# A change to a kernel

A Trainium2 kernel in Tile. Each change is traced through the code before it is run; then its result is given, and at the end why.

## The inputs

From the reference program:

~~~python
D_MODEL = 1024
BATCH = 1
SEQ = 256
DEPTH = 1
DA_HEAD_DIM = 128
DA_HEADS = D_MODEL // (2 * DA_HEAD_DIM)
SW_HEAD_DIM = 64
SW_HEADS = D_MODEL // SW_HEAD_DIM
SW_KV_HEADS = SW_HEADS // 8
WINDOW = 128
Q_BLOCK = 128
N_EXPERTS = 32
TOP_K = 4
D_FF = D_MODEL
SWIGLU_LIMIT = 7.0
SWIGLU_ALPHA = 1.702
MOE_BLOCK = 256
LN_EPS = 1e-5
DEEPNORM_ALPHA = (2.0 * DEPTH) ** 0.25
DEEPNORM_BETA = (8.0 * DEPTH) ** -0.25
NEG_INF = -1e30
DA_QK_COLS = DA_HEADS * 2 * DA_HEAD_DIM
DA_V_COLS = DA_HEADS * 2 * DA_HEAD_DIM
SW_Q_COLS = SW_HEADS * SW_HEAD_DIM
SW_KV_COLS = SW_KV_HEADS * SW_HEAD_DIM
D_IN = 2 * DA_QK_COLS + DA_V_COLS + SW_Q_COLS + 2 * SW_KV_COLS + 2 * D_MODEL
kernel_name = 'hybrid_diffattn_swa_moe_deepnorm'
_drawn_inputs = setup_inputs
def setup_inputs(seed: int = 0) -> dict:
    key = jax.random.key(seed)
    ks = jax.random.split(key, 14)
    f32 = jnp.float32
    x = jax.random.normal(ks[0], (BATCH, SEQ, D_MODEL), f32)
    col_scale = jnp.concatenate([
        jnp.ones((2 * DA_QK_COLS,), f32),
        jnp.full((DA_V_COLS,), DEEPNORM_BETA, f32),
        jnp.ones((SW_Q_COLS + SW_KV_COLS,), f32),
        jnp.full((SW_KV_COLS,), DEEPNORM_BETA, f32),
        jnp.ones((2 * D_MODEL,), f32)])
    w_in = jax.random.normal(ks[1], (DEPTH, D_MODEL, D_IN), f32) * (D_MODEL ** -0.5) * col_scale
    w_o = jax.random.normal(ks[2], (DEPTH, D_MODEL, D_MODEL), f32) * (D_MODEL ** -0.5) * DEEPNORM_BETA
    lambda_qk = jax.random.normal(ks[3], (DEPTH, 4, DA_HEAD_DIM), f32) * 0.1
    subln_g = 1.0 + 0.02 * jax.random.normal(ks[4], (DEPTH, 2 * DA_HEAD_DIM), f32)
    sinks = 0.5 * jax.random.normal(ks[5], (DEPTH, SW_HEADS), f32)
    ln_g = 1.0 + 0.02 * jax.random.normal(ks[6], (DEPTH, 2, D_MODEL), f32)
    ln_b = 0.02 * jax.random.normal(ks[7], (DEPTH, 2, D_MODEL), f32)
    w_router = jax.random.normal(ks[8], (DEPTH, D_MODEL, N_EXPERTS), f32) * (D_MODEL ** -0.5)
    b_router = 0.01 * jax.random.normal(ks[9], (DEPTH, N_EXPERTS), f32)
    w_up = jax.random.normal(ks[10], (DEPTH, N_EXPERTS, D_MODEL, 2 * D_FF), f32) * (D_MODEL ** -0.5) * DEEPNORM_BETA
    b_up = 0.01 * jax.random.normal(ks[11], (DEPTH, N_EXPERTS, 2 * D_FF), f32)
    w_down = jax.random.normal(ks[12], (DEPTH, N_EXPERTS, D_FF, D_MODEL), f32) * (D_FF ** -0.5) * DEEPNORM_BETA
    b_down = 0.01 * jax.random.normal(ks[13], (DEPTH, N_EXPERTS, D_MODEL), f32)
    return {'x': x, 'w_in': w_in, 'w_o': w_o, 'lambda_qk': lambda_qk, 'subln_g': subln_g,
            'sinks': sinks, 'ln_g': ln_g, 'ln_b': ln_b, 'w_router': w_router, 'b_router': b_router,
            'w_up': w_up, 'b_up': b_up, 'w_down': w_down, 'b_down': b_down}
def setup_inputs(seed=0):
    import zlib
    import numpy as np
    out = dict(_drawn_inputs(seed))
    spreads = {}
    factors = {'subln_g': 22.805, 'sinks': 37.13, 'b_router': 7.803, 'b_up': 26.671, 'b_down': 8.0}
    for name, (base, spread) in spreads.items():
        noise = np.random.default_rng([zlib.crc32(name.encode()), seed]).standard_normal(out[name].shape)
        drawn = base * np.exp(spread * noise) if base else spread * noise
        out[name] = jnp.asarray(drawn.astype(out[name].dtype))
    for name, factor in factors.items():
        out[name] = (out[name] * factor).astype(out[name].dtype)
    return out
~~~

## The kernel

This version passes the check below. Parts that the changes do not touch are left out, as marked.

~~~python
import math
from contextlib import ExitStack
import concourse.bass as bass
import concourse.tile as tile
from concourse import mybir
from concourse._compat import with_exitstack
from concourse.masks import make_identity
F32 = mybir.dt.float32
F32R = mybir.dt.float32r
BF = mybir.dt.bfloat16
I32 = mybir.dt.int32
U32 = mybir.dt.uint32
AF = mybir.ActivationFunctionType
OP = mybir.AluOpType
AX = mybir.AxisListType
PSUM = bass.MemoryType.PSUM
# ... lines 17 to 20 left out
NOT_HERE = 1000.0
def _rows(src, p, offset, row, n):
    return bass.AP(tensor=src.tensor, offset=src.offset + offset, ap=[[row, p], [1, n]])
@with_exitstack
def tile_hybrid(ctx, tc, x, w_in, w_o, lambda_qk, subln_g, sinks, ln_g, ln_b,
                w_router, b_router, w_up, b_up, w_down, b_down, out):
    nc = tc.nc
    D = 1024
    NE = 32
    S = 64
    Q = 32
    NX = (256 - S) // Q
    keep = ctx.enter_context(tc.tile_pool(name="keep", bufs=1, side="left"))
    slots_a = ctx.enter_context(tc.tile_pool(name="slots_a", bufs=1, side="left"))
    ctx.enter_context(tc.manual_schedule())
    def pool(stack, name, side="right", **kw):
        return stack.enter_context(tc.tile_pool(name=name, bufs=1, side=side, reuse_waits="tile", **kw))
    ident = keep.tile([128, 128], F32, name="ident")
    make_identity(nc, ident)
    iota_s = keep.tile([128, S], F32, name="iota_s")
    nc.gpsimd.iota(iota_s, pattern=[[1, S]], base=-int(NOT_HERE), channel_multiplier=0,
                   allow_small_or_imprecise_dtypes=True)
    iota_e = keep.tile([128, NE], F32, name="iota_e")
    nc.gpsimd.iota(iota_e, pattern=[[1, NE]], base=0, channel_multiplier=0, allow_small_or_imprecise_dtypes=True)
    mhalf = keep.tile([128, 8], F32, name="mhalf")
    nc.gpsimd.memset(mhalf, -0.5)
    ones = keep.tile([128, 128], BF, name="ones")
    nc.gpsimd.memset(ones, 1.0)
    bits = keep.tile([1, NE], F32, name="bits")
    tri = keep.tile([128, 128], BF, name="tri")
    hs = keep.tile([128, 2, 3, 8, 128], BF, name="hs")
    rankp = keep.tile([128, 2, NE], F32, name="rankp")
    gmat = keep.tile([128, 2, NE], F32, name="gmat")
    over = keep.tile([1, 5], I32, name="over")
    extra = keep.tile([1, NE], I32, name="extra")
    top = keep.tile([128, 2, 8], F32, name="top")
    idx = keep.tile([128, 2, 8], U32, name="idx")
# ... lines 58 to 63 stand in the diff
    first = [slots_a.tile([128, 8, D], F32, name=f"w{k}") for k in range(3)]
    ring = [first[1], None, first[2], first[0], None]
    def load(k, parts=None, n=None):
        e, i = divmod(k, 3)
        if e >= NE:
            return
        n = n or (4 if k > 3 * NE - 8 else 2)
        c = 8192 // n
        src = (w_up, e * D * 2048 + i * 8192, 16384) if i < 2 else (w_down, e * D * D, 8192)
        for part in parts or range(n):
            if k == 3 * NE - 1:
                ch, jh = divmod(part, 2)
                cs = slice(ch * 512, (ch + 1) * 512)
                nc.sync.dma_start(out=ring[k % 5][:, 4 * jh:4 * jh + 4, cs],
                                  in_=w_down[0, e].rearrange("(p j) c -> p j c", j=8)[:, 4 * jh:4 * jh + 4, cs])
            else:
                nc.sync.dma_start(out=ring[k % 5].rearrange("p j c -> p (j c)")[:, part * c:(part + 1) * c],
                                  in_=_rows(src[0], 128, src[1] + part * c, src[2], c))
    def weights(e):
        u = [ring[(3 * e + i) % 5].rearrange("p (j a) c -> p j (a c)", a=2) for i in range(2)]
        return u[0], u[1], ring[(3 * e + 2) % 5]
# ... lines 85 to 88 left out
    pp = hpsum.enter_context(tc.tile_pool(name="pp", bufs=2, side="left", space=PSUM, reuse_waits="tile"))
    ps = sc_x.enter_context(tc.tile_pool(name="ps", bufs=4, side="right", space=PSUM, reuse_waits="tile"))
    xn = wk.tile([128, 2, D], F32, name="xn", tag="bigK")
    for tt in range(2):
        for q in range(2):
            cs = slice(q * 512, (q + 1) * 512)
            nc.sync.dma_start(out=xn[:, tt, cs], in_=x[0, tt * 128:(tt + 1) * 128, cs])
# ... lines 96 to 107 left out
    nc.sync.dma_start(out=lq, in_=_rows(lambda_qk, 128, 0, 0, 512).rearrange("p (a b) -> p a b", a=4))
    sub = wk.tile([128, 256], F32, name="sub")
    nc.sync.dma_start(out=sub, in_=_rows(subln_g, 128, 0, 0, 256))
    sink = wk.tile([128, 16], F32, name="sink")
    nc.sync.dma_start(out=sink, in_=_rows(sinks, 128, 0, 0, 16))
# ... lines 113 to 119 left out
    nc.sync.dma_start(out=br, in_=_rows(b_router, 128, 0, 0, NE))
    fold = hp.tile([128, NE], F32, name="fold")
    dist = wk.tile([128, 256], F32, name="dist")
    nc.gpsimd.iota(dist, pattern=[[-1, 256]], base=128, channel_multiplier=1, allow_small_or_imprecise_dtypes=True)
    far = wa.tile([128, 256], F32, name="far", tag="a", bufs=2)
    distw = wk.tile([128, 256], F32, name="distw")
    nc.vector.tensor_scalar(far, dist, 0.0, BIG, op0=OP.is_lt, op1=OP.mult)
    nc.vector.tensor_scalar(distw, dist, 128.0, BIG, op0=OP.is_ge, op1=OP.mult)
# ... lines 128 to 130 left out
    def cut(src, shape, by):
        hi = hp.tile(shape, F32R, name="hi", bufs=2)
        lo = hp.tile(shape, F32R, name="lo", bufs=2)
        nc.scalar.copy(hi, src)
        by.tensor_sub(lo, src, hi)
        return hi, lo
    def src_of(w, kind, g, by):
        if kind == "t":
            return cut(w[:, :, g * 128:(g + 1) * 128], [128, 8, 128], by)
        ch, jq = g // 4, g % 4
        return cut(w[:, 2 * jq:2 * jq + 2, ch * 512:(ch + 1) * 512], [128, 2, 512], by)
# ... lines 142 to 146 left out
    def add(w, kind, groups, by):
# ... lines 148 to 158 left out
    def proj_n(i, jq, acc):
        hi, lo = made.pop(i)
        for tts in ((0,), (1,)) if jq in (0, 3) else ((0, 1),):
            for n, (a, b) in enumerate(((xh, hi), (xl, hi), (xh, lo))):
                for jj in range(2):
                    j = 2 * jq + jj
                    for tt in tts:
                        nc.tensor.matmul(acc[tt], a[:, j, tt * 128:(tt + 1) * 128], b[:, jj, :],
                                         start=(j == 0 and n == 0), stop=(j == 7 and n == 2))
    at, aT = {}, {}
    def scores_a(h):
        slope = 2.0 ** (-2.0 * (h + 1))
        for qi in (0, 1):
            K = (qi + 1) * 128
            p = ps.tile([128, 2, 256], F32, name="sc")
# ... lines 174 to 177 left out
            nc.vector.scalar_tensor_tensor(s[:, :, :K], dist[:, None, 256 - K:].to_broadcast([128, 2, K]),
                                           -slope, p[:, :, :K], op0=OP.mult, op1=OP.add)
            st = wa.tile([128, 6], F32, name="st", bufs=4)
            nc.vector.tensor_reduce(st[:, 0:2], s[:, :, :K], AX.X, OP.max, negate=True)
            at[h, qi] = (s, st, K)
    def exp_a(h):
        for qi in (0, 1):
            s, st, K = at[h, qi]
# ... lines 186 to 188 left out
    def mix_a(h):
        for qi in (0, 1):
            s, st, K = at[h, qi]
            nc.vector.reciprocal(st[:, 4:6], st[:, 2:4])
            nc.vector.tensor_scalar(s[:, 1, :K], s[:, 1, :K], st[:, 5:6], lam, op0=OP.mult, op1=OP.mult)
            a = wa.tile([128, 256], F32, name="a", bufs=2)
            nc.vector.scalar_tensor_tensor(a[:, :K], s[:, 0, :K], st[:, 4:5], s[:, 1, :K],
                                           op0=OP.mult, op1=OP.subtract)
            at[h, qi] = a
    def trans_a(h):
        p = pp.tile([128, 4, 128], F32, name="tr")
        nc.tensor.transpose(p[:, 0, :], at[h, 0][:, :128], ident)
        for k in range(2):
            nc.tensor.transpose(p[:, 1 + k, :], at[h, 1][:, k * 128:(k + 1) * 128], ident)
        aT[h] = wa.tile([128, 3, 128], F32, name="aT", bufs=2)
        nc.scalar.copy(aT[h], p[:, :3, :])
    def out_a(h):
        p = ps.tile([128, 2, 256], F32, name="sc")
        hc = slice(h * 256, (h + 1) * 256)
# ... lines 208 to 210 left out
        nc.scalar.copy(oa[:, :, hc], p)
        for qi in range(2):
            j = wa.tile([128, 256], F32, name="junk")
            nc.vector.scalar_tensor_tensor(j, p[:, qi, :], 1.0, oa[:, qi, hc], op0=OP.mult, op1=OP.mult,
                                           accum_out=ss[:, qi, h:h + 1])
    def norm_a():
        nc.vector.tensor_scalar(ss, ss, 1.0 / 256.0, EPS, op0=OP.mult, op1=OP.add)
        nc.gpsimd.tensor_tensor(ss.rearrange("p a b -> p (a b)"), ss.rearrange("p a b -> p (a b)"), mhalf, OP.pow)
    def norm_some(qi, h):
        hc = slice(h * 256, (h + 1) * 256)
        nc.vector.scalar_tensor_tensor(oa[:, qi, hc], oa[:, qi, hc], ss[:, qi, h:h + 1], sub, op0=OP.mult, op1=OP.mult)
# ... lines 222 to 224 left out
    def scores_b(b):
        qi, pr0, npr = batches[b]
        K = (qi + 1) * 128
        sb[b] = wb.tile([128, 2, npr, K], F32, name="sb", bufs=2)
        dd = distw if qi else dist[:, 128:]
        p = [ps.tile([128, npr, K], F32, name="sc") for o in range(2)]
        for i in range(npr):
            pr = pr0 + i
            for o in range(2):
                half = slice(o * 64, (o + 1) * 64)
                nc.tensor.matmul(p[o][:, i, :], qbT[half, pr, qi * 128:(qi + 1) * 128],
                                 kbT[half, pr // 4, :K], start=True, stop=True)
        for i in range(npr):
            for o in range(2):
                nc.vector.scalar_tensor_tensor(sb[b][:, o, i, :], dd, -slope_b[2 * (pr0 + i) + o],
                                               p[o][:, i, :], op0=OP.mult, op1=OP.add)
        sk = sink.rearrange("p (h o) -> p o h", o=2)[:, :, pr0:pr0 + npr]
        st = wb.tile([128, 3, 2, npr], F32, name="stb", bufs=2)
        stb[b] = st
        m, sm, es = st[:, 0], st[:, 1], st[:, 2]
        nc.vector.tensor_reduce(m, sb[b], AX.X, OP.max)
        nc.vector.tensor_max(m, m, sk)
        nc.vector.tensor_sub(es, sk, m)
        nc.vector.tensor_scalar(m, m, -1.0, None, op0=OP.mult)
# ... lines 249 to 256 left out
    def mix_b(b):
# ... lines 258 to 260 left out
        nc.vector.tensor_mul(sb[b], sb[b], sm[:, :, :, None].to_broadcast(list(sb[b].shape)))
    def trans_b(b):
        qi, pr0, npr = batches[b]
        nk = qi + 1
        sbT[b] = wb.tile([128, 2, nk, npr, 128], F32, name="sbT", bufs=2)
        for o in range(2):
            p = pp.tile([128, nk, npr, 128], F32, name="tr")
            for kt in range(nk):
                for i in range(npr):
                    nc.tensor.transpose(p[:, kt, i, :], sb[b][:, o, i, kt * 128:(kt + 1) * 128], ident)
            if o == 0:
                nc.scalar.copy(sbT[b][:, o], p)
            else:
                nc.vector.tensor_copy(sbT[b][:, o], p)
    def out_b(b):
        qi, pr0, npr = batches[b]
        g = pr0 // 4
        p = ps.tile([128, npr, 128], F32, name="sc")
# ... lines 279 to 282 left out
        nc.scalar.copy(mT[:, pr0:pr0 + npr, qi * 128:(qi + 1) * 128], p)
# ... lines 284 to 298 left out
    i_qa = add(w_qa, "t", range(8), nc.vector)
    i_ka = add(w_ka, "t", range(8), nc.vector)
    i_kv = add(w_kv, "t", range(2), nc.vector)
    i_va = add(w_va, "n", range(1), nc.vector)
    add(w_va, "n", range(1, 8), nc.gpsimd)
    cut_bu = []
    for cs in (slice(0, 1024), slice(1024, 2048)):
        cut_bu += [
            lambda cs=cs: nc.scalar.copy(bups[:, cs], bu[:, cs]),
            lambda cs=cs: nc.vector.tensor_sub(bu[:, cs], bu[:, cs], bups[:, cs]),
            lambda cs=cs: [nc.scalar.copy(bups[32 * k:32 * k + 32, cs], bu[32 * k:32 * k + 32, cs]) for k in (1, 2)],
            lambda cs=cs: nc.vector.tensor_sub(bu[64:96, cs], bu[64:96, cs], bups[64:96, cs]),
            lambda cs=cs: nc.scalar.copy(bups[64:96, cs], bu[64:96, cs])]
    ls = wk.tile([128, 2], F32, name="ls")
    lam = wk.tile([128, 1], F32, name="lam")
    more_prep = [
        lambda: nc.vector.tensor_mul(lq[:, 0, :], lq[:, 0, :], lq[:, 1, :]),
        lambda: nc.vector.tensor_mul(lq[:, 1, :], lq[:, 2, :], lq[:, 3, :]),
        lambda: nc.vector.tensor_reduce(ls, lq[:, 0:2, :], AX.X, OP.add),
        lambda: nc.scalar.activation(ls, ls, AF.Exp),
        lambda: nc.vector.scalar_tensor_tensor(lam, ls[:, 0:1], LAM_INIT, ls[:, 1:2], op0=OP.add, op1=OP.subtract),
        lambda: nc.vector.tensor_scalar(sub, sub, 1.0 - LAM_INIT, None, op0=OP.mult),
# ... lines 321 to 323 left out
    for tt in range(2):
        for q in range(2):
            p = pp.tile([128, 4, 128], F32, name="tr")
            for j in range(4):
                nc.tensor.transpose(p[:, j, :], xn[:, tt, (4 * q + j) * 128:(4 * q + j + 1) * 128], ident)
            if tt == q == 1:
                prefetch(0)
            a = (slice(None), slice(4 * q, 4 * q + 4), slice(tt * 128, (tt + 1) * 128))
            nc.scalar.copy(xh[a], p)
# ... lines 333 to 341 left out
    w_qb = first[0]
    load_cols(w_qb, 3072, 1024)
    i_qb = add(w_qb, "t", range(8), nc.gpsimd)
    kaT = wk.tile([128, 8, 256], F32, name="kaT", tag="bigK")
    for g in range(8):
        p = proj_t(i_ka + g)
        nc.scalar.copy(kaT[:, g, :], p)
        prefetch(i_ka + g + 2)
        cut_bu.pop(0)()
        if more_prep:
            more_prep.pop(0)()
    w_ga = first[1]
    load_cols(w_ga, 4352, 1024)
# ... lines 355 to 360 stand in the diff
        nc.gpsimd.memset(bits[:, i:i + 1], float(1 << (i % 16)))
    kbT = wk.tile([128, 2, 256], F32, name="kbT")
    vb = wk.tile([128, 2, 128], F32, name="vb")
    vbT = wa.tile([128, 256], F32, name="vbT", tag="junk")
    p = proj_t(i_kv)
    prefetch(i_va)
    for g in range(2):
        for o in range(2):
            nc.scalar.copy(kbT[o * 64:(o + 1) * 64, g, :], p[g * 64:(g + 1) * 64])
    p = proj_t(i_kv + 1)
    nc.scalar.copy(vbT, p)
    prefetch(i_va + 1)
    def vb_back():
        p = pp.tile([128, 4, 128], F32, name="tr")
        for tt in range(2):
            nc.tensor.transpose(p[:, tt, :], vbT[:, tt * 128:(tt + 1) * 128], ident)
        nc.scalar.copy(vb, p[:, 0:2, :])
        cut_bu.pop(0)()
    at_step(0, vb_back)
    oa = hp.tile([128, 2, D], F32, name="oa", tag="bigO")
    ss = hp.tile([128, 2, 4], F32, name="ss")
    va = wk.tile([128, 2, D], F32, name="va", tag="bigV")
    def natural(i0, step, evac):
        for ch in range(2):
            acc = [pp.tile([128, 512], F32, name="pj") for _ in range(2)]
            for jq in range(4):
                i = i0 + 4 * ch + jq
                proj_n(i, jq, acc)
                if jq == 3:
                    for tt in range(2):
                        evac(tt, slice(ch * 512, (ch + 1) * 512), acc[tt])
                prefetch(i + 2)
                run(step + 4 * ch + jq)
    natural(i_va, 0, lambda tt, cs, p: nc.scalar.copy(va[:, tt, cs], p))
    w_gb = first[2]
    load_cols(w_gb, 5376, 1024)
    i_gb = add(w_gb, "t", range(8), nc.gpsimd)
    qbT = wk.tile([128, 8, 256], F32, name="qbT", tag="bigK")
    mT = hp.tile([128, 8, 256], F32, name="mT", tag="bigM")
    for g in range(8):
# ... lines 401 to 403 left out
        if g == 4:
            wa_x.close()
            wb = pool(wb_x, "wb")
        run(8 + g)
    w_out = first[0].rearrange("p j c -> p (j c)").rearrange("p (a j c) -> p a j c", a=2, j=8)
    for ch in range(2):
        nc.sync.dma_start(out=w_out[:, ch], in_=w_o[0, :, ch * 512:(ch + 1) * 512].rearrange("(j p) c -> p j c", p=128))
    ga = wk.tile([128, 2, D], F32, name="ga", tag="bigV")
    natural(i_ga, 16, lambda tt, cs, p: nc.scalar.copy(ga[:, tt, cs], p))
    load(0)
    gb = {}
    def gate_a(ch):
        cs = slice(ch * 512, (ch + 1) * 512)
        nc.scalar.activation(ga[:, :, cs], ga[:, :, cs], AF.Sigmoid)
        nc.vector.tensor_mul(oa[:, :, cs], oa[:, :, cs], ga[:, :, cs])
    def join(pr):
        p = pp.tile([128, 2, 128], F32, name="tr")
        for tt in range(2):
            nc.tensor.transpose(p[:, tt, :], oa[:, tt, pr * 128:(pr + 1) * 128], ident)
        nc.vector.tensor_mul(mT[:, pr, :], mT[:, pr, :], gb[pr])
        nc.vector.tensor_add(mT[:, pr, :], mT[:, pr, :], p.rearrange("p a b -> p (a b)"))
# ... lines 425 to 440 left out
    ring[1] = pool(ctx, "slot_b1", side="left").tile([128, 8, D], F32, name="w3")
    load(1)
    y_pool = ctx.enter_context(tc.tile_pool(name="y_pool", bufs=1, side="right", space=PSUM, reuse_waits="tile"))
    y = [[y_pool.tile([128, 512], F32, name=f"y{tt}{ch}") for ch in range(2)] for tt in range(2)]
    h_t = hp.tile([128, 2, D], F32, name="h_t", tag="xh")
    for tt in range(2):
        nc.sync.dma_start(out=h_t[:, tt, :], in_=x[0, tt * 128:(tt + 1) * 128, :])
    lngb = hp.tile([128, 2, D], F32, name="lngb", tag="xl")
    nc.sync.dma_start(out=lngb[:, 0, :], in_=_rows(ln_g, 128, 0, 0, D))
    nc.sync.dma_start(out=lngb[:, 1, :], in_=_rows(ln_b, 128, 0, 0, D))
    load(2)
    ident_a = hp.tile([128, 128], F32, name="ident_a")
    nc.gpsimd.tensor_scalar(ident_a, ident, ALPHA, None, op0=OP.mult)
    lg = hp.tile([128, 2, NE], F32, name="lg")
    hereb = hp.tile([128, 2, NE], BF, name="hereb")
# ... lines 456 to 458 left out
    def project(tt, ch, between=None):
        p = pp.tile([128, 512], F32, name="pj")
        for pr in range(8):
            if between:
                between(pr)
            nc.tensor.matmul(p, mT[:, pr, tt * 128:(tt + 1) * 128], w_out[:, ch, pr, :],
                             start=(pr == 0), stop=(pr == 7))
        cs = slice(ch * 512, (ch + 1) * 512)
        nc.vector.scalar_tensor_tensor(h_t[:, tt, cs], h_t[:, tt, cs], ALPHA, p, op0=OP.mult, op1=OP.add)
        nc.vector.bn_stats(hst[:, tt, ch, :], h_t[:, tt, cs])
    def norm_h(tt):
# ... lines 470 to 472 left out
        for ch in range(2):
            cs = slice(ch * 512, (ch + 1) * 512)
            nc.vector.scalar_tensor_tensor(h_t[:, tt, cs], h_t[:, tt, cs], mv[:, 0:1], lngb[:, 0, cs],
                                           op0=OP.subtract, op1=OP.mult)
            nc.vector.scalar_tensor_tensor(h_t[:, tt, cs], h_t[:, tt, cs], mv[:, 2:3], lngb[:, 1, cs],
                                           op0=OP.mult, op1=OP.add)
    rests = {}
    def cut_h(tt, k):
        left = rests.get(tt, h_t[:, tt].rearrange("p (i j) -> p j i", j=8))
        if tt not in rests:
            rests[tt] = hp.tile([128, 8, 128], F32, name="res", tag="hi", bufs=2)
        for jh in range(2):
            js = slice(4 * jh, 4 * jh + 4)
            nc.scalar.copy(hs[:, tt, k, js], left[:, js])
        return left
    def left_h(tt, k, left, jh, by):
        js = slice(4 * jh, 4 * jh + 4)
        by.tensor_sub(rests[tt][:, js], left[:, js], hs[:, tt, k, js])
    def turn_h(tt, q):
        p = pp.tile([128, 4, 128], F32, name="tr")
        for j in range(4):
            nc.tensor.transpose(p[:, j, :], h_t[:, tt, (4 * q + j) * 128:(4 * q + j + 1) * 128], ident)
        (nc.vector.tensor_copy, nc.scalar.copy)[q](hT[:, 4 * q:4 * q + 4, :], p)
    def logits(tt):
        p = pp.tile([128, 512], F32, name="pj")
        for j in range(8):
            g = j % 4
            nc.tensor.matmul(p[g * NE:(g + 1) * NE, :128], wr[:, j, :], hT[:, j, :], start=(j < 4), stop=(j >= 4),
                             tile_position=(0, g * NE))
        nc.vector.tensor_copy(lT, p[:, :128])
    def choose(tt):
# ... lines 504 to 508 left out
        eq = hp.tile([128, 4, NE], F32, name="eq", tag="gbt", bufs=3)
        nc.vector.tensor_tensor(eq, iota_e[:, None, :].to_broadcast([128, 4, NE]),
                                idx[:, tt, 0:4, None].to_broadcast([128, 4, NE]), OP.is_equal)
        with nc.allow_low_precision("sums of four of 0 and 1, at most one of them 1"):
            nc.vector.tensor_reduce(hereb[:, tt], eq.rearrange("p k e -> p e k"), AX.X, OP.add)
    def start_y(tt, chs=(0, 1)):
        for ch in chs:
            nc.tensor.matmul(y[tt][ch], ident_a, h_t[:, tt, ch * 512:(ch + 1) * 512], start=True, stop=False,
                             skip_group_check=True)
    def join_some(pr):
        if 1 <= pr <= 3:
            join(4 + pr)
# ... lines 521 to 523 left out
    project(1, 0, lambda pr: turn_h(0, pr - 6) if pr > 5 else None)
    logits(0)
    load(3, (0,), 2)
    project(1, 1, lambda pr: choose(0) if pr == 2 else None)
    for k in range(2):
        left = cut_h(0, k)
        for jh in range(2):
            left_h(0, k, left, jh, nc.gpsimd)
# ... lines 532 to 538 left out
    left = cut_h(1, 0)
    left_h(1, 0, left, 0, nc.gpsimd)
    logits(1)
    left_h(1, 0, left, 1, nc.vector)
    start_y(1, (1,))
    choose(1)
    left = cut_h(1, 1)
    left_h(1, 1, left, 0, nc.gpsimd)
    left_h(1, 1, left, 1, nc.vector)
    cut_h(1, 2)
    prk = pp.tile([128, 2, NE], F32, name="tr")
    nc.tensor.matmul(prk[:, 0, :], tri, hereb[:, 0, :], start=True, stop=True)
    nc.tensor.matmul(prk[:, 1, :], ones, hereb[:, 0, :], start=True, stop=False)
    nc.tensor.matmul(prk[:, 1, :], tri, hereb[:, 1, :], start=False, stop=True)
    nc.vector.scalar_tensor_tensor(rankp, hereb, -NOT_HERE, prk, op0=OP.mult, op1=OP.add)
    pc = pp.tile([128, 512], F32, name="pj")
    for tt in range(2):
        nc.tensor.matmul(pc[0:1, :NE], ones[:, 0:1], hereb[:, tt, :], start=(tt == 0), stop=(tt == 1))
    nc.vector.tensor_copy(count, pc[0:1, :NE])
    hpsum.close()
    hx.close()
# ... lines 560 to 566 stand in the diff
            nc.vector.tensor_tensor(eq[:, tt], iota_e[:, None, :].to_broadcast([128, 4, NE]),
                                    idx[:, tt, 0:4, None].to_broadcast([128, 4, NE]), OP.is_equal)
        nc.vector.tensor_reduce(gs, gate, AX.X, OP.add)
        nc.vector.reciprocal(gs, gs)
# ... lines 571 to 578 stand in the diff
            nc.vector.tensor_scalar(f if k else c, count, float(S + Q * k), None, op0=OP.is_gt)
            if k < 2:
                nc.vector.tensor_mul(w, f if k else c, bits)
                nc.vector.tensor_reduce(word[:, 2 * k:2 * k + 2], w.rearrange("p (a b) -> p a b", a=2), AX.X, OP.add)
            if k == 0:
                nc.vector.tensor_copy(word[:, 4:5], c[:, 0:1])
            if k == 1:
                nc.vector.tensor_add(word[:, 4:5], word[:, 4:5], word[:, 2:3])
                nc.vector.tensor_add(word[:, 4:5], word[:, 4:5], word[:, 3:4])
                nc.vector.tensor_copy(over, word)
            if k:
                nc.vector.tensor_add(c, c, f)
        nc.vector.tensor_copy(extra, c)
    def add_b_down(bd):
# ... lines 593 to 599 stand in the diff
                nc.tensor.matmul(y[tt][ch], gT[:, tt, :], bd[:NE, ch * 512:(ch + 1) * 512], start=False,
                                 stop=False, skip_group_check=True)
    def place(rk, n, ph=None):
        ph = mp.tile([128, 2, n], BF, name=f"ph{n}") if ph is None else ph
# ... lines 604 to 613 stand in the diff
            for tt in range(2):
                for k in range(3):
                    nc.tensor.matmul(p[:, j, :], hs[:, tt, k, j, :], ph[:, tt, :],
                                     start=(tt == 0 and k == 0), stop=(tt == 1 and k == 2))
# ... lines 618 to 628 stand in the diff
        return pm.tile([128, 128, 2, 2], F32, name=f"h{b}", bufs=1)
    def up(e, n, b, h, xg, u, js):
        G = 128 // n
        def cols16(t, q):
            o = 16 // G * q + 4 * b
            return t.rearrange("p (i r) -> p i r", r=16)[:, :, o:o + 4]
        if js[0] == 0:
            for q in range(G):
                nc.tensor.matmul(h[q * n:(q + 1) * n], sel[:, e:e + 1].to_broadcast([96, n]), cols16(bups, q),
                                 start=True, stop=False, tile_position=(0, q * n))
        for j in js:
# ... lines 640 to 689 stand in the diff
        p = down(d, Q, [actT], p and p[2])
        for o in range(4):
            (nc.vector.tensor_copy, nc.scalar.copy)[o % 2](
                yb[o // 2 * S:o // 2 * S + Q, o % 2 * 256:(o % 2 + 1) * 256], p[o * Q:(o + 1) * Q, :256])
    def more_back(pgt, yb):
        for tt in range(2):
            for o in range(2):
                part = slice(o * S, o * S + Q)
                nc.tensor.matmul(y[tt][o], pgt[part, tt, :], yb[part], start=False, stop=False,
                                 skip_group_check=True, tile_position=(o * S, 0))
    def is_over(e, k=0):
        return tc.If(((words[2 * k + e // 16] >> (e % 16)) & 1) == 1, preferred_fallthrough_block=False)
    ring[4] = pool(ctx, "slot_b2", side="left").tile([128, 8, D], F32, name="w4")
# ... lines 703 to 731 stand in the diff
                n = nc.values_load(extra[:, e:e + 1], min_val=1, max_val=NX,
# ... lines 733 to 754 stand in the diff
        h = [h_tile(0), h_tile(1)]
        for j in range(4):
            for b in range(2):
                up(e, S, b, h[b], xg_of[e], u0, (j,))
            if e == 0 and j % 2:
                load(5, (j // 2,), 2)
        if e == 0:
# ... lines 762 to 790 stand in the diff
            if e == NE - 2:
# ... lines 792 to 823 stand in the diff
    def second_norm():
        for tt in range(2):
            nc.vector.bn_stats(st[:, tt, 0, :], y[tt][0])
        for tt in range(2):
            nc.vector.bn_stats(st[:, tt, 1, :], y[tt][1])
            nc.vector.bn_aggr(mv[:, tt, 0:2], st[:, tt])
            rstd_of(mv[:, tt, 2:3], mv[:, tt, 1:2])
        nc.vector.scalar_tensor_tensor(mv[:, 0, 3:4], mv[:, 0, 0:1], -1.0, mv[:, 0, 2:3], op0=OP.mult, op1=OP.mult)
        nc.scalar.activation(ot[:, 0, 512:], y[0][1], AF.Identity, bias=mv[:, 0, 3:4], scale=mv[:, 0, 2:3])
        nc.gpsimd.tensor_mul(ot[:, 0, 512:], ot[:, 0, 512:], tail[:, 0, 512:])
        nc.gpsimd.tensor_add(ot[:, 0, 512:], ot[:, 0, 512:], tail[:, 1, 512:])
        for tt, ch in ((0, 0), (1, 0), (1, 1)):
            cs = slice(ch * 512, (ch + 1) * 512)
            nc.vector.scalar_tensor_tensor(ot[:, tt, cs], y[tt][ch], mv[:, tt, 0:1], tail[:, 0, cs],
                                           op0=OP.subtract, op1=OP.mult)
            nc.vector.scalar_tensor_tensor(ot[:, tt, cs], ot[:, tt, cs], mv[:, tt, 2:3], tail[:, 1, cs],
                                           op0=OP.mult, op1=OP.add)
        for tt, ch, by in ((0, 0, nc.sync), (1, 0, nc.sync), (0, 1, nc.scalar), (1, 1, nc.sync)):
# ... lines 842 to 850 stand in the diff
def kernel(**inputs):
    import numpy as _np
    import concourse.bacc as _bacc
    import concourse.tile as _tile
    from concourse import mybir as _mybir
    from concourse.bass_utils import run_bass_kernel_spmd as _run
    nc = _bacc.Bacc("TRN2", target_bir_lowering=False, num_devices=1)
    arrays, args = {}, []
    for name in _INS:
        a = _np.ascontiguousarray(inputs[name])
        arrays[f"in_{name}_dram"] = a
        args.append(nc.dram_tensor(f"in_{name}_dram", a.shape, _mybir.dt.from_np(a.dtype), kind="ExternalInput").ap())
    args.append(nc.dram_tensor("out_0_dram", _OUT, F32, kind="ExternalOutput").ap())
    with _tile.TileContext(nc) as tc:
# ... lines 865 to 867 left out
~~~

## The check

Each version is built for the chip and then run in the instruction-level simulator with its race detector on. The run must end, and the outputs must be finite and agree with the reference within bounds. A version can fail by a data race, a semaphore race, a deadlock, NaN or inf, wrong values, a read of memory that it has not written, or a refusal by the build. The simulator fills memory that was never written with NaN and refuses most reads of bytes that still belong to an earlier tile. Tile gives a tile its slot at its first write; tiles of one tag take their slots in the order in which the code first writes them, while other ready work may be reordered; a deadlock over slots is found when the kernel is built.

## Change 1, to the kernel above

~~~diff
--- before.py
+++ after.py
@@ -58,6 +58,8 @@
     count = keep.tile([1, NE], F32, name="count")
     bups = keep.tile([96, 2048], BF, name="bups")
     sel = keep.tile([96, NE], BF, name="sel")
+    slot = keep.tile([128, 2], F32, name="slot")
+    nc.gpsimd.iota(slot, pattern=[[0, 2]], base=0, channel_multiplier=1, allow_small_or_imprecise_dtypes=True)
     def rstd_of(dst, var):
         nc.vector.tensor_scalar(dst, var, EPS, None, op0=OP.add)
         nc.gpsimd.tensor_tensor(dst, dst, mhalf[:, :1], OP.pow)
@@ -355,6 +357,8 @@
     i_ga = add(w_ga, "n", range(8), nc.gpsimd)
     for k in range(3):
         nc.gpsimd.tensor_copy(sel[32 * k:32 * k + 32, :], ident[32 * k:32 * k + 32, 32 * k:32 * k + 32])
+    nc.vector.tensor_scalar(slot[:, 1:2], slot[:, 1:2], float(S), -float(S), op0=OP.is_ge, op1=OP.mult)
+    nc.vector.tensor_add(slot[:, 0:1], slot[:, 0:1], slot[:, 1:2])
     for k in range(4):
         nc.gpsimd.tensor_copy(fold[32 * k:32 * k + 32, :], ident[32 * k:32 * k + 32, 32 * k:32 * k + 32])
     for i in range(NE):
@@ -560,7 +564,7 @@
     def gates():
         gate = mp.tile([128, 2, 4], F32, name="gate")
         gs = mp.tile([128, 2], F32, name="gs")
-        eq = mp.tile([128, 2, 4, NE], F32, name="eq", tag="sg")
+        eq = mp.tile([128, 2, 4, NE], F32, name="eq", tag="sg", bufs=1)
         nc.vector.tensor_sub(gate, top[:, :, 0:4], top[:, :, 0:1].to_broadcast([128, 2, 4]))
         nc.scalar.activation(gate, gate, AF.Exp)
         for tt in range(2):
@@ -571,8 +575,18 @@
         nc.vector.tensor_mul(gate, gate, gs[:, :, None].to_broadcast([128, 2, 4]))
         nc.vector.tensor_mul(eq, eq, gate[:, :, :, None].to_broadcast([128, 2, 4, NE]))
         nc.vector.tensor_reduce(gmat, eq.rearrange("p t k e -> p t e k"), AX.X, OP.add)
+        left = eq[:, :, 0]
+        for k in range(3):
+            nc.vector.tensor_copy(gm3[:, :, :, k], left if k else gmat)
+            if k < 2:
+                nc.vector.tensor_sub(left, left if k else gmat, gm3[:, :, :, k])
+    def turn_ranks():
+        p = pm.tile([128, 2, 128], F32, name="pr", tag="m")
+        for tt in range(2):
+            nc.tensor.transpose(p[:NE, tt, :], rankp[:, tt, :], ident)
+        nc.vector.tensor_scalar(rankT, p[:NE], NOT_HERE, None, op0=OP.add)
     def counts():
-        cnt = mp.tile([1, 3, NE], F32, name="cnt", tag="sg")
+        cnt = mp.tile([1, 3, NE], F32, name="cnt", tag="sg", bufs=1)
         word = mp.tile([1, 5], F32, name="word")
         c, f, w = (cnt[:, k, :] for k in range(3))
         for k in range(NX):
@@ -593,7 +607,7 @@
         p = pm.tile([128, 2, 128], F32, name="pb", tag="m")
         for tt in range(2):
             nc.tensor.transpose(p[:NE, tt, :], gmat[:, tt, :], ident)
-        gT = mp.tile([NE, 2, 128], F32, name="gT", tag="sg")
+        gT = mp.tile([NE, 2, 128], F32, name="gT", tag="sg", bufs=1)
         nc.vector.tensor_copy(gT, p[:NE])
         for tt in range(2):
             for ch in range(2):
@@ -604,10 +618,18 @@
         for tt in range(2):
             nc.vector.tensor_scalar(ph[:, tt, :], iota_s[:, :n], rk[:, tt:tt + 1], None, op0=OP.is_equal)
         return ph
-    def place_back(pg, e, rk, r, n):
+    def place_back(pg, rk, r, n):
         for tt in range(2):
             nc.gpsimd.tensor_scalar(pg[:, tt], iota_s[:, None, :n].to_broadcast([128, r, n]), rk[:, tt:tt + 1],
-                                    gmat[:, tt, e:e + 1], op0=OP.is_equal, op1=OP.mult)
+                                    None, op0=OP.is_equal)
+    def slot_gates(ph, e, n, p, gs=None):
+        for tt in range(2):
+            for o in range(128 // n):
+                nc.tensor.matmul(p[o * n:(o + 1) * n], ph[:, tt, :], gm3[:, tt, e, :],
+                                 start=(tt == 0), stop=(tt == 1), tile_position=(0, o * n))
+        gs = mp.tile([128, 1], F32, name="gs") if gs is None else gs
+        nc.vector.tensor_reduce(gs, p, AX.X, OP.add)
+        return gs
     def gather(ph, n, p=None, xg=None, copy=nc.scalar.copy):
         p = pm.tile([128, 8, n], F32, name="p", tag="m") if p is None else p
         for j in range(8):
@@ -618,11 +640,22 @@
         xg = mp.tile([128, 8, n], F32, name="xg", tag="xg") if xg is None else xg
         copy(xg, p)
         return xg
+    halves = [slice(r * S, (r + 1) * S) for r in range(2)]
+    def ways_back(e):
+        p = pm.tile([128, 2, 256], F32, name="p2", tag="m")
+        for k in range(2):
+            for r in range(2):
+                one = e - 1 + (r ^ k)
+                nc.tensor.matmul(p[halves[r], k, :], sel[:NE, one:one + 1].to_broadcast([NE, S]),
+                                 rankT.rearrange("p a b -> p (a b)"), start=True, stop=True, tile_position=(0, r * S))
+        wb = mp.tile([128, 2, 2, 128], F32R, name="wb", bufs=1)
+        nc.vector.tensor_scalar(wb.rearrange("p k a b -> p k (a b)"), p, slot[:, 0:1], None, op0=OP.is_equal)
+        return wb
     def way_back(pg, pgt=None, p=None):
         p = pm.tile([128, 2, 128], F32, name="p2", tag="m") if p is None else p
         for tt in range(2):
             nc.tensor.transpose(p[:, tt, :], pg[:, tt].rearrange("p o s -> p (o s)"), ident)
-        pgt = mp.tile([128, 2, 128], F32, name="pgt", tag="pgt") if pgt is None else pgt
+        pgt = mp.tile([128, 2, 128], F32, name="pgt", tag="pgt", bufs=1) if pgt is None else pgt
         nc.vector.tensor_copy(pgt, p)
         return pgt
     def h_tile(b):
@@ -640,50 +673,61 @@
             for q in range(G):
                 nc.tensor.matmul(h[q * n:(q + 1) * n], xg[:, j, :], cols16(u[:, j % 4, :], q),
                                  start=False, stop=(j == 7), tile_position=(0, q * n))
-    def swiglu(h, act, tmp=None):
+    def swiglu(h, act, gs, tmp=None):
         gt = h[:, :, :, 0].rearrange("p i c -> p c i")
         ut = h[:, :, :, 1].rearrange("p i c -> p c i")
-        g, sg, u = tmp or (mp.tile([128, 2, 128], F32, name="g", bufs=1), mp.tile([128, 2, 128], F32, name="sg"),
+        g, sg, u = tmp or (mp.tile([128, 2, 128], F32, name="g", bufs=1), mp.tile([128, 2, 128], F32, name="sg", bufs=1),
                            mp.tile([128, 2, 128], F32, name="u", bufs=1))
         nc.vector.tensor_scalar(g, gt, 7.0, None, op0=OP.min)
         nc.scalar.activation(sg, g, AF.Sigmoid, scale=1.702)
         nc.vector.tensor_scalar(u, ut, 7.0, -7.0, op0=OP.min, op1=OP.max)
         nc.vector.scalar_tensor_tensor(u, u, 1.0, g, op0=OP.add, op1=OP.mult)
-        nc.vector.tensor_mul(act, u, sg)
+        nc.vector.scalar_tensor_tensor(act, u, gs, sg, op0=OP.mult, op1=OP.mult)
     def trans(act, actT, p=None):
         p = pm.tile([128, 2, 128], F32, name="pt", tag="m") if p is None else p
         for c in range(2):
             nc.tensor.transpose(p[:, c, :], act[:, c, :], ident)
         nc.scalar.copy(actT, p)
-    def down(d, n, actT, p=None):
+    def down(d, n, actT, p=None, swap=0):
         G = 128 // n
         w = D // G
         p = pm.tile([128, 512], F32, name="pd", tag="m") if p is None else p
         for k in range(8):
             q, c = divmod(k, 8 // G)
-            for o in range(G):
-                nc.tensor.matmul(p[o * n:(o + 1) * n, :w], actT[c // 2][:, c % 2, q * n:(q + 1) * n], d[:, k, o * w:(o + 1) * w],
-                                 start=(k == 0), stop=(k == 7), tile_position=(0, o * n))
+            for r in range(G):
+                o = r ^ swap
+                nc.tensor.matmul(p[r * n:(r + 1) * n, :w], actT[c // 2][:, c % 2, q * n:(q + 1) * n], d[:, k, o * w:(o + 1) * w],
+                                 start=(k == 0), stop=(k == 7), tile_position=(0, r * n))
         return p
-    def last_down(d, actT, yb):
+    def keep_two(r, o, cs, p):
+        at = (halves[r], o, cs)
+        nc.scalar.copy(yh[at], p)
+        nc.vector.tensor_sub(yl[at], p, yh[at])
+    def last_down(d, actT):
         for ch in range(2):
             p = [pm.tile([128, 512], F32, name="pd", tag="m"), pm.tile([128, 512], F32, name="pd", tag=f"h{ch}", bufs=1)]
             for k in range(8):
                 q, c = divmod(k, 4)
                 for o in range(2):
                     cs = slice(ch * 512 + o * 256, ch * 512 + (o + 1) * 256)
-                    nc.tensor.matmul(p[o][o * S:(o + 1) * S, :256], actT[c // 2][:, c % 2, q * S:(q + 1) * S], d[:, k, cs],
+                    nc.tensor.matmul(p[o][halves[o], :256], actT[c // 2][:, c % 2, q * S:(q + 1) * S], d[:, k, cs],
                                      start=(k == 0), stop=(k == 7), tile_position=(0, o * S))
                 if ch == 1 and k == 3:
-                    combine(pgt, yb, (0,))
+                    last_back(0)
             for o in range(2):
-                (nc.vector.tensor_copy, nc.scalar.copy)[o](yb[S:, ch, o * 256:(o + 1) * 256],
-                                                           p[o][o * S:(o + 1) * S, :256])
-    def combine(pgt, yb, chs=(0, 1), last=False):
-        for tt in range(2):
-            for o in chs:
-                nc.tensor.matmul(y[tt][o], pgt[:, tt, :], yb[:, o, :], start=False, stop=last,
-                                 skip_group_check=True)
+                keep_two(o, ch, slice(o * 256, (o + 1) * 256), p[o][halves[o], :256])
+        last_back(1)
+    def back(at, o, rows, k, cs=slice(0, 512), tts=(0, 1), **kw):
+        for part in (yh, yl):
+            for tt in tts:
+                nc.tensor.matmul(y[tt][o][:, cs], at[rows, k, tt, :], part[rows, o, cs], start=False,
+                                 stop=False, skip_group_check=True, **kw)
+    def last_back(ch):
+        for o in range(2):
+            back(wb, ch, halves[o], 1 - o, slice(o * 256, (o + 1) * 256), tile_position=(o * S, 0))
+    def combine(at):
+        for o in range(2):
+            back(at, o, slice(0, 128), o)
     def more_down(d, act, actT, pg, pgt, yb, p=None):
         trans(act, actT, p and p[0])
         way_back(pg, pgt, p and p[1])
@@ -703,29 +747,34 @@
     load(4)
     mp = ctx.enter_context(tc.tile_pool(name="moe", bufs=2, side="left", reuse_waits="tile"))
     pm = ctx.enter_context(tc.tile_pool(name="pm", bufs=2, side="left", space=PSUM, reuse_waits="tile"))
-    bd = mp.tile([NE, D], F32, name="bd", bufs=1)
-    nc.sync.dma_start(out=bd, in_=b_down[0])
-    xg_of, pgt, yb, pg = {}, None, None, None
-    xg_of[0] = gather(place(rankp[:, :, 0], S), S)
+    yh, yl = (mp.tile([128, 2, 512], F32R, name=k, bufs=1) for k in ("yh", "yl"))
+    gm3 = mp.tile([128, 2, NE, 3], BF, name="gm3", bufs=1)
+    rankT = mp.tile([NE, 2, 128], BF, name="rankT", bufs=1)
+    xg_of, gs_of = {}, {}
+    ph = place(rankp[:, :, 0], S)
+    xg_of[0] = gather(ph, S)
     counts()
     gates()
+    turn_ranks()
+    gs_of[0] = slot_gates(ph, 0, S, pm.tile([128, 3], F32, name="ps", tag="m"))
     def general():
-        d = ring[2]
+        d = ring[SLOT]
         df = d.rearrange("p j c -> p (j c)")
         act2 = mp.tile([128, 2, 128], F32, name="more", bufs=1)
         actT2 = mp.tile([128, 2, 128], F32, name="moreT", bufs=1)
         yb2 = mp.tile([128, 512], F32, name="yb2", bufs=1)
-        pgt2 = mp.tile([128, 2, 128], F32, name="pgt2", tag="pgt")
-        pg2 = mp.tile([128, 2, 4, Q], F32, name="pg2", tag="pg")
+        pgt2 = mp.tile([128, 2, 128], F32, name="pgt2", tag="pgt", bufs=1)
+        pg2 = mp.tile([128, 2, 4, Q], F32, name="pg2", tag="pg", bufs=1)
         rk = mp.tile([128, 2], F32, name="rk")
         ph2 = mp.tile([128, 2, Q], BF, name=f"ph{Q}")
         xg2 = mp.tile([128, 8, Q], F32, name="xg", tag="xg")
-        tmp = [mp.tile([128, 2, 128], F32, name=k, **kw) for k, kw in (("g", {"bufs": 1}), ("sg", {}), ("u", {"bufs": 1}))]
+        gs2 = mp.tile([128, 1], F32, name="gs")
+        tmp = [mp.tile([128, 2, 128], F32, name=k, **kw) for k, kw in (("g", {"bufs": 1}), ("sg", {"bufs": 1}), ("u", {"bufs": 1}))]
         m = [pm.tile([128, 512], F32, name=f"m{k}", tag="m") for k in range(2)]
         three = [m[k].rearrange("p (a b) -> p a b", b=128)[:, 0:2] for k in range(2)]
         for e in range(NE):
             def again(i):
-                nc.sync.dma_start(out=df, in_=_rows(w_up, 128, e * D * 2048 + i * 8192, 16384, 8192))
+                nc.scalar.dma_start(out=df, in_=_rows(w_up, 128, e * D * 2048 + i * 8192, 16384, 8192))
                 return d.rearrange("p (j a) c -> p j (a c)", a=2)
             with is_over(e, 1 if e else 0):
                 nc.vector.tensor_scalar(rk, rankp[:, :, e], float(S if e else S - Q), None, op0=OP.subtract)
@@ -733,22 +782,22 @@
                                    skip_runtime_bounds_check_because="a count of at most 256 tokens")
                 with tc.For_i(1 if e else 0, n, 1):
                     nc.vector.tensor_scalar(rk, rk, float(Q), None, op0=OP.subtract)
-                    place_back(pg2, e, rk, 4, Q)
+                    place_back(pg2, rk, 4, Q)
                     place(rk, Q, ph2)
                     gather(ph2, Q, m[0].rearrange("p (a b) -> p a b", b=Q)[:, 0:8], xg2)
+                    slot_gates(ph2, e, Q, m[0][:, 256:259], gs2)
                     h2 = m[1].rearrange("p (i a b) -> p i a b", a=2, b=2)
                     for i in range(2):
                         up(e, Q, 0, h2, xg2, again(i), range(4 * i, 4 * i + 4))
-                    swiglu(h2, act2, tmp)
-                    nc.sync.dma_start(out=df, in_=_rows(w_down, 128, e * D * D, 8192, 8192))
+                    swiglu(h2, act2, gs2, tmp)
+                    nc.scalar.dma_start(out=df, in_=_rows(w_down, 128, e * D * D, 8192, 8192))
                     more_down(d, act2, actT2, pg2, pgt2, yb2, three + [m[0]])
                     more_back(pgt2, yb2)
+    LATE = 25
+    SLOT = (3 * LATE + 2) % 5
     for e in range(NE):
         par = e % 2
         u0, u1, d = weights(e)
-        if par == 0:
-            pg = mp.tile([128, 2, 2, S], F32, name="pg", tag="pg")
-        place_back(pg[:, :, par:par + 1], e, rankp[:, :, e], 1, S)
         ph = place(rankp[:, :, e + 1], S) if e + 1 < NE else None
         act = [mp.tile([128, 2, 128], F32, name=f"act{b}", bufs=1) for b in range(2)]
         actT = [mp.tile([128, 2, 128], F32, name=f"actT{b}", bufs=1) for b in range(2)]
@@ -762,29 +811,32 @@
             words = [nc.values_load(over[:, k:k + 1], skip_runtime_bounds_check_because="a word of 16 flags")
                      for k in range(5)]
         if par == 1:
-            pgt = way_back(pg)
+            wb = ways_back(e)
         if e < NE - 2:
             for b in range(2):
                 up(e, S, b, h[b], xg_of[e], u1, range(4, 8))
-                swiglu(h[b], act[b])
+                swiglu(h[b], act[b], gs_of[e])
         else:
             for j in range(4, 8):
                 for b in range(2):
                     up(e, S, b, h[b], xg_of[e], u1, (j,))
             for b in range(2):
-                swiglu(h[b], act[b])
+                swiglu(h[b], act[b], gs_of[e])
         if e > 0:
             with is_over(e):
                 act2 = mp.tile([128, 2, 128], F32, name="more", bufs=1)
-                pg2 = mp.tile([128, 2, 4, Q], F32, name="pg2", tag="pg")
+                pg2 = mp.tile([128, 2, 4, Q], F32, name="pg2", tag="pg", bufs=1)
                 rk = mp.tile([128, 2], F32, name="rk")
                 nc.vector.tensor_scalar(rk, rankp[:, :, e], float(S), None, op0=OP.subtract)
-                xg2 = gather(place(rk, Q), Q, pm.tile([128, 8, Q], F32, name="p", tag="h0", bufs=1))
-                place_back(pg2, e, rk, 4, Q)
-                h2 = h_tile(1)
+                ph2 = place(rk, Q)
+                p = pm.tile([128, 512], F32, name="p", tag="h0", bufs=1)
+                xg2 = gather(ph2, Q, p[:, :256].rearrange("p (a b) -> p a b", b=Q))
+                gs2 = slot_gates(ph2, e, Q, p[:, 256:259])
+                place_back(pg2, rk, 4, Q)
+                h2 = h_tile(0)
                 for i, u in enumerate((u0, u1)):
                     up(e, Q, 0, h2, xg2, u, range(4 * i, 4 * i + 4))
-                swiglu(h2, act2)
+                swiglu(h2, act2, gs2)
             load(3 * e + 5)
         if e < NE - 1:
             load(3 * e + 6)
@@ -792,32 +844,37 @@
                 tail = ring[3 * NE % 5]
                 for k in range(2):
                     nc.sync.dma_start(out=tail[:, k, :], in_=_rows((ln_g, ln_b)[k], 128, D, 0, D))
-        if e == 22:
+                bd = tail[:NE, 2, :]
+                nc.sync.dma_start(out=bd, in_=b_down[0])
+        if par == 0 and e > 0:
+            combine(wb)
+        if e == NE - 1:
+            for r in range(2):
+                back(wb, r, halves[r], r, tile_position=(r * S, 0))
             add_b_down(bd)
-        if par == 0 and e > 0:
-            combine(pgt, yb)
+        ptg = pm.tile([128, 512], F32, name="ptg", tag="h0", bufs=1)
         if e + 1 < NE:
             xg_of[e + 1] = gather(ph, S, copy=nc.vector.tensor_copy)
-        for b in range(2):
-            trans(act[b], actT[b])
-        if par == 0:
-            yb = mp.tile([128, 2, 512], F32, name="yb", bufs=1)
-        mine = slice(par * S, (par + 1) * S)
+            gs_of[e + 1] = slot_gates(ph, e + 1, S, ptg[:, 256:259])
+        trans(act[0], actT[0], ptg[:, :256].rearrange("p (a b) -> p a b", b=128))
+        trans(act[1], actT[1])
         if e < NE - 1:
-            p = down(d, S, actT)
-            for o in range(2):
-                (nc.vector.tensor_copy, nc.scalar.copy)[o](yb[mine, o, :], p[o * S:(o + 1) * S, :])
+            p = down(d, S, actT, swap=par)
+            for r in range(2):
+                keep_two(r, r ^ par, slice(0, 512), p[halves[r]])
         else:
-            last_down(d, actT, yb)
+            last_down(d, actT)
         if e > 0:
             with is_over(e):
                 actT2 = mp.tile([128, 2, 128], F32, name="moreT", bufs=1)
                 yb2 = mp.tile([128, 512], F32, name="yb2", bufs=1)
-                pgt2 = mp.tile([128, 2, 128], F32, name="pgt2", tag="pgt")
+                pgt2 = mp.tile([128, 2, 128], F32, name="pgt2", tag="pgt", bufs=1)
                 more_down(d, act2, actT2, pg2, pgt2, yb2)
                 more_back(pgt2, yb2)
         load(3 * e + 7)
-    combine(pgt, yb, (1,), last=True)
+        if e == LATE:
+            with tc.If(words[4] > 0, preferred_fallthrough_block=False):
+                general()
     ot = tail[:, 4:6, :]
     mv = mp.tile([128, 2, 4], F32, name="mv", bufs=1)
     st = mp.tile([128, 2, 2, 6], F32, name="st", bufs=1)
@@ -842,9 +899,6 @@
             cs = slice(ch * 512, (ch + 1) * 512)
             by.dma_start(out=out[0, tt * 128:(tt + 1) * 128, cs], in_=ot[:, tt, cs])
     second_norm()
-    with tc.If(words[4] > 0, preferred_fallthrough_block=False):
-        general()
-        second_norm()
 _INS = ['x', 'w_in', 'w_o', 'lambda_qk', 'subln_g', 'sinks', 'ln_g', 'ln_b', 'w_router', 'b_router',
         'w_up', 'b_up', 'w_down', 'b_down']
 _OUT = (1, 256, 1024)
~~~

### Trace

1. The hunks in order.
- `slot` [128,2] fp32 in `keep`, filled by iota with the partition number, then reduced modulo S=64 by two VectorE operations.
- `eq`, `cnt`, `gT`, `sg` (tag "sg"), `pgt`, `pg2` go to `bufs=1`.
- `gates` splits `gmat` into three bf16 parts `gm3`; `turn_ranks` transposes `rankp` through PSUM tag "m" into bf16 `rankT`.
- `place_back` drops the gate; `slot_gates` forms a gate per slot by matmul; `ways_back` builds `wb` (float32r) from `sel`, `rankT`, `slot`.
- `swiglu` multiplies by `gs`; `down` gains `swap`; `keep_two` writes `yh`, `yl` (float32r); `back`, `last_back`, `combine` accumulate into `y`.
- `bd` moves into `tail[:NE, 2, :]`; `add_b_down` moves to e=31; `ptg` takes PSUM tag "h0".
- `general()` uses `ring[SLOT]`, ScalarE DMAs, and runs at the end of e=25; the trailing `If` and second `second_norm` go; `stop=last` goes.

2. `slot`: both columns hold p. `is_ge 64` times -64, added, gives p mod 64. Both writes precede the first read at e=1.

3. `gm3`: k=0 copies `gmat`, `left = gmat - part0`; k=1 copies `left` and subtracts; k=2 copies. `left` is `eq[:, :, 0]`, dead after the reduce into `gmat`. The three parts sum to the gate at about 24 bits.

4. `rankT`: `rankp = prk - 1000*hereb`. Adding 1000 gives the rank (0..255, exact in bf16) for a routed token, and rank+1000, rounded but far above 63, otherwise. `sel[:NE]` is a 32×32 identity, so the matmul copies row `one` to 64 partitions. Both operands are bf16 on partitions 0..31.

5. Do the slot gates match the rows of `h`? `h[q*n:(q+1)*n]` holds slot s at partition q*n+s; `slot_gates` writes `p[o*n:(o+1)*n]` alike. The loop is tt outer, o inner, so groups o=0,1 are open together in one bank. The Trainium skill, "PSUM — Partial Sum Buffer", states that `first_mm` clears bits only in the quadrants written, and warns about two groups in one quadrant. For n=64 the groups take quadrants 0-1 and 2-3, for n=32 one each. The `gather` groups in the same bank (`p[:, :256]`, `m[0]`) are finished beforehand and their data stay. In `ptg`, the transposes follow the slot matmuls on TensorE and accumulate nothing. Empty slots get gate 0.

6. Layout of `yh`. Even e: `keep_two(r, r, …)` writes [half0, ch0] and [half1, ch1]. Odd e, `o = r ^ 1`: [half0, ch1] and [half1, ch0]. `ways_back(e)`, e odd: k=0 holds half0 = e-1, half1 = e; k=1 holds half0 = e, half1 = e-1. `combine` uses k=o: ch0 rows are (even, odd), ch1 rows (odd, even). Both agree. At e=2 `combine(wb)` precedes e=2's `keep_two`, and all four quarters were written by e=0 and e=1; e=30 combines 28 and 29.

7. The last pair. At e=31 `back(wb, r, halves[r], r)` takes expert 30: wb[half0,k0] and wb[half1,k1], both e-1, with its quarters. `last_down` then writes `keep_two(o, ch, o*256…)`. `last_back(ch)` uses k=1-o: half0,k1 is e, half1,k0 is e. `last_back(0)` runs at ch=1, k=3, after ch=0's `keep_two`; it reads only the column ranges just written.

8. Do two row tiles meet in one bank? In step 7's first call, r=0 writes `y[tt][0]` and r=1 writes `y[tt][1]`, separate tiles. In `last_back`:
`back(wb, ch, halves[o], 1 - o, slice(o * 256, (o + 1) * 256), tile_position=(o * S, 0))`
For ch=0, o=0, row tile 0: y[0][0][:, :256], y[1][0][:, :256], then the same two for `yl`. For o=1, row tile 64: y[0][0][:, 256:], y[1][0][:, 256:], and again. Each `y[tt][ch]` is [128,512] fp32, one 2 KiB bank, and every output covers 128 partitions. So matmul 3 (row tile 0) and matmul 5 (row tile 64) write the bank of y[0][0]; matmuls 4 and 6 that of y[1][0]. The same page states that different row tiles may not access one bank together, that software must synchronise them, and that such writes raised the collision error. The Trainium skill, "TensorE: Matmul & The Clock Gate", states that matmuls start and end in program order, but that distinct row groups run concurrently, a few ns apart. Order therefore does not exclude overlap. Tile gives two TensorE instructions queue order only. No other engine's instruction lies between the two `back` calls. The operands of o=1 come from the second `keep_two`; for ch=0 these were issued half a `down` earlier, so a wait on them does not cover the o=0 matmuls of `last_back`. Nothing orders the pair: a PSUM bank conflict.

9. `more_back` for comparison: row tile o*64 writes `y[tt][o]`, one bank per row tile. The removed `combine(pgt, yb, (0,))` used all 128 rows. The conflict is new with this change.

10. `general()` at e=25: SLOT = 77 % 5 = 2. Chunk 77 is `d` of e=25, consumed by `down`. `load(3*25+7)` = `load(82)` targets ring[82 % 5] = ring[2] and stands before the `If`. Chunk 82 is `u1` of e=27 (81, 82, 83). If `general()` runs, `again` and the `w_down` DMA overwrite ring[2] after that load, and nothing reloads it: expert 27 gets wrong weights.

11. Does it run? `word[4]` is c[0] plus the flags of count > 96; c[0] is count[0] > 64. The mean count is 256·4/32 = 32, the router bias has spread 0.078 against logits near unit spread, so counts stay roughly 20 to 50. The branch is very probably skipped, and step 10 stays latent.

12. `bd`: `tail` = ring[96 % 5] = ring[1], whose last chunk, 91, is `u1` of e=30, read before the DMA at e=30. Rows 0, 1 hold the norm, row 2 `bd`, rows 4:6 `ot`: disjoint. The read at e=31 follows.

13. Slots. Tag "sg", one slot: `cnt`, `eq`, each `sg`, `gT` at e=31 after `swiglu`; each is dead before the next. In `general`, `tmp` likewise. Tag "h0": `h[0]`, branch `p`, `h2`, `ptg` and, at e=31, `last_down`'s `pd`, in sequence; `gs2` and `xg2` leave `p` before `h2` is written. Tag "gs", two slots: `gs_of[e]` dies in `swiglu`, before `gs2` and `gs_of[e+1]`. In `general`, `gs_of[26]` and `gs2` take two; tag "xg" holds `xg_of[26]` and `xg2`. PSUM: y 4, m 2, h0, h1 = 8 banks.

14. Legality and space. `keep_two` has one PSUM input. `yh`+`yl` add 4 KiB over `yb`; `wb` 2 KiB, `gm3`, `rankT` under 1 KiB; `bd` (4 KiB) and halved tags are freed. On a float32r matmul with 64 rows at row 64, and on a group left without `stop`, the Trainium skill does not say the build refuses; `last_mm` has no effect on the chip.

15. Weighing. The index mapping holds. The overwrite of ring[2] needs a branch these inputs very probably do not take. The unordered writes from row tiles 0 and 64 into one bank in `last_back` lie on the path always run. A build refusal is possible but not shown. The forecast is a PSUM bank conflict at `last_back(0)` in e=31.

Verdict before the run: it fails with a data race (chance of passing: 25 in 100).

### Result

The version failed with a data race.

~~~text
PsumBankConflict: PSUM bank conflict (core 0): PE WRITE(y00_2058) and the earlier PE WRITE(y00_2058) both use PSUM bank 4, partitions 0-31, and nothing orders them: the earlier instruction is PE instruction #7169 and engine PE is only synchronized with PE instructions through #7158. PSUM collision: two Tensor Engine matmuls from different row tiles (stationary operands at SBUF partitions 0 and 64, tiling mode 64x128) write the same PSUM bank quadrant (partitions 0-127 and 0-127) without ordering. The PE array runs different row tiles of one tiling mode concurrently; on trn2 this is NRT error 1004 (PSUM_COLLISION) at 4 or more fp32 columns per matmul and silently wrong sums at 1-2 columns.
Prior Instruction I-20100 :  PE Matmult wait:S[DVE_49]>=1452 out=[dt.float32@y00_2058_set:[[512, 128], [1, 256]]] in=[dt.float32r@yl_2264_set:[[1024, 64], [1, 256]], dt.float32r@wb_19871_set+256:[[512, 64], [1, 128]]] start_tensor_calc=False stop_tensor_calc=False tile_size=(64, 128) tile_position=(0, 0) 
Current Instruction I-20102 :  PE Matmult wait:S[Activation_49]>=705 out=[dt.float32@y00_2058_set+256:[[512, 128], [1, 256]]] in=[dt.float32r@yh_2263_set+65792:[[1024, 64], [1, 256]], dt.float32r@wb_19871_set+32768:[[512, 64], [1, 128]]] start_tensor_calc=False stop_tensor_calc=False tile_size=(64, 128) tile_position=(64, 0) 
~~~

## Trying a fix

Step 8 found this. I-20100 is the `yl` matmul from row tile 0 and I-20102 the `yh` matmul from row tile 64, both into `y00`, bank 4; PE is synchronized only through #7158, short of #7169. Each bank must keep to one row tile, as in `more_back`.

~~~diff
--- before.py
+++ after.py
@@ -711,10 +711,10 @@
                 for o in range(2):
                     cs = slice(ch * 512 + o * 256, ch * 512 + (o + 1) * 256)
-                    nc.tensor.matmul(p[o][halves[o], :256], actT[c // 2][:, c % 2, q * S:(q + 1) * S], d[:, k, cs],
-                                     start=(k == 0), stop=(k == 7), tile_position=(0, o * S))
+                    nc.tensor.matmul(p[o][halves[ch], :256], actT[c // 2][:, c % 2, q * S:(q + 1) * S], d[:, k, cs],
+                                     start=(k == 0), stop=(k == 7), tile_position=(0, ch * S))
                 if ch == 1 and k == 3:
                     last_back(0)
             for o in range(2):
-                keep_two(o, ch, slice(o * 256, (o + 1) * 256), p[o][halves[o], :256])
+                keep_two(ch, ch, slice(o * 256, (o + 1) * 256), p[o][halves[ch], :256])
         last_back(1)
     def back(at, o, rows, k, cs=slice(0, 512), tts=(0, 1), **kw):
@@ -724,6 +724,5 @@
                                  stop=False, skip_group_check=True, **kw)
     def last_back(ch):
-        for o in range(2):
-            back(wb, ch, halves[o], 1 - o, slice(o * 256, (o + 1) * 256), tile_position=(o * S, 0))
+        back(wb, ch, halves[ch], 1 - ch, tile_position=(ch * S, 0))
     def combine(at):
         for o in range(2):
~~~

Channel half `ch` now sits in `halves[ch]`, and `wb` at `1 - ch` holds expert 31 there, so row tile 0 alone writes `y[tt][0]` and row tile 64 alone `y[tt][1]`. Expert 30's quarters are read before `keep_two` replaces them. No tile is added. The two `down` groups share a column tile but have separate banks. Wrong values or a late fault remain possible; step 10's overwrite stays latent behind a branch unlikely to be taken. Chance of passing: 82 in 100.

The patched version passed the check.

The run confirms the one-row-tile-per-bank arrangement in simulation; the patched version was not run on a chip. It cures the fault without added order. `last_down`'s two groups give up separate column tiles, and `last_back` its two row tiles. "must keep to one row tile" is too strong: a wait also serves. "row tile 64 alone `y[tt][1]`" holds within `last_back`; `combine` and `add_b_down` write there too. Step 10's `ring[2]` overwrite still needs mending.

## Why change 1 failed

The rule that decides the case comes from the Trainium skill, "PSUM — Partial Sum Buffer": different row tiles may not access one bank together, and software must synchronise them. Before the change, the closing `combine` calls used all 128 rows, so they had no second row tile to meet. A chip could be harmed too: that page reports an error at four or more fp32 columns, and these matmuls have 256.

The trace in hindsight. The forecast before the run was right, and step 8 decided it. Step 14's doubt is settled: the patched version passed with 64-row float32r matmuls and groups left without `stop`. Step 11 rested on an estimate of the counts; neither result says whether `general()` ran. Step 13's bank total also rested on the close of `sc_x`, the stack of `ps`, which no printed line shows; `hpsum.close()`, which ends `pp`, is printed. The second fault, step 10's overwrite of `ring[2]` after `load(82)`, still stands in the patched version; since that version passed, the branch was likely skipped, so the effect was probably not run.

To carry over. Where a change adds matmuls with different row values in `tile_position`, list the PSUM tile that each row tile writes. Disjoint columns of one bank quadrant and TensorE program order do not separate different row tiles of one tiling mode; what serves is, for instance, a bank of its own for each row tile, a wait or an explicit drain between them, or matmuls that use all 128 rows.
